# A change to a kernel

A Trainium2 kernel in raw Bass. Each change is traced through the code before it is run; then its result is given, and at the end why.

## The inputs

From the reference program:

~~~python
D_MODEL = 1024
BATCH = 1
SEQ = 512
DEPTH = 1
HEAD_DIM = 64
RWKV_HEADS = 8
RWKV_WIDTH = RWKV_HEADS * HEAD_DIM
DECAY_LORA = 32
AAA_LORA = 32
ATTN_HEADS = 8
ATTN_WIDTH = ATTN_HEADS * HEAD_DIM
MIX_WIDTH = RWKV_WIDTH + ATTN_WIDTH
Q_RANK = 256
KV_RANK = 128
IDX_HEADS = 4
IDX_DIM = 64
TOPK_MAX = 256
Q_BLOCK = 128
NORM_EPS = 1e-6
LN_EPS = 1e-5
GN_EPS = 64e-5
SHIFT_SIZES = [RWKV_WIDTH, RWKV_WIDTH, RWKV_WIDTH, DECAY_LORA, AAA_LORA]
SHIFT_COLS = sum(SHIFT_SIZES)
IN_SIZES = [SHIFT_COLS, RWKV_WIDTH, Q_RANK, KV_RANK, IDX_DIM, IDX_HEADS, ATTN_WIDTH]
IN_COLS = sum(IN_SIZES)
SHIFT_SPLITS = np.cumsum(SHIFT_SIZES)[:-1].tolist()
IN_SPLITS = np.cumsum(IN_SIZES)[:-1].tolist()
D_A = D_MODEL
K_A = 3
D_B = D_MODEL
K_B = 31
N_MEM = 256
N_HEADS = 4
HEAD_DIM_2 = D_MODEL // N_HEADS
D_ATT = N_HEADS * HEAD_DIM_2
N_BRANCH = 3
D_FF = 2816
K_F = 3
EPS = 1e-6
IN_SPLITS_2 = (3 * D_A, 3 * D_A + 2 * D_B, 3 * D_A + 2 * D_B + D_ATT)
_drawn_inputs = setup_inputs
def setup_inputs(seed=0):
    out = dict(first_inputs(seed))
    for name, value in second_inputs(seed + 1).items():
        if name != "x":
            out[name + "_2"] = value
    return out
def setup_inputs(seed=0):
    import zlib
    import numpy as np
    out = dict(_drawn_inputs(seed))
    spreads = {}
    factors = {'k_k': 200.0,
     'gn_b': 5.464,
     'q_norm_g': 4.515,
     'kv_norm_g': 7.221,
     'kidx_g': 4.918,
     'kidx_b': 8.0,
     'norm_mix_g_2': 2.976,
     'norm_mem_g_2': 25.097,
     'b_gate_2': 8.0,
     'conv_b_bias_2': 18.218,
     'ln_b_g_2': 63.256,
     'ln_b_b_2': 64.0,
     'norm_ffn_g_2': 13.893,
     'norm_final_g_2': 22.62,
     'w_up': 2.744,
     'gn_g': 3.164}
    for name, (base, spread) in spreads.items():
        noise = np.random.default_rng([zlib.crc32(name.encode()), seed]).standard_normal(out[name].shape)
        drawn = base * np.exp(spread * noise) if base else spread * noise
        out[name] = __import__('jax').numpy.asarray(drawn.astype(out[name].dtype))
    for name, factor in factors.items():
        out[name] = (out[name] * factor).astype(out[name].dtype)
    return out
~~~

## The kernel

This version passes the check below. Parts that the changes do not touch are left out, as marked.

~~~python
from contextlib import ExitStack
import numpy as np
import concourse.bass as bass
from concourse import mybir
F32 = mybir.dt.float32
F32R = mybir.dt.float32r
ALU = mybir.AluOpType
ACT = mybir.ActivationFunctionType
X_AXIS = mybir.AxisListType.X
P = 128
D = 1024
T = 512
CH = D // P
NT = T // P
# ... lines 15 to 17 left out
MEM = 256
MH = 4
FF = 2816
FC = FF // P
TOPK = 128
KAPPA = float(np.exp(-0.5))
NORM_EPS, LN_EPS, GN_EPS, EPS2 = 1e-6, 1e-5, 64e-5, 1e-6
# ... lines 25 to 27 left out
BANKS = 8
# ... lines 29 to 34 left out
    def add(what, i, pieces, nk=CH, k0=0):
# ... lines 36 to 86 left out
PARAM_AT = {}
_at = 0
for _name, _rows in PARAM_ROWS:
    PARAM_AT[_name] = _at
    _at += _rows
PARAM_COLS = -(-_at // P) * P
# ... lines 93 to 98 left out
def build(nc, dram, out):
# ... lines 100 to 102 left out
    with ctx:
        base = -(-nc.sbuf_base // 32) * 32
        def at(name, offset, shape, dt=F32):
            return nc.alloc_sbuf_tensor_at(name, [P] + shape, dt, offset=base + offset)
        sems = {}
        def sem(name):
            if name not in sems:
                sems[name] = ctx.enter_context(nc.semaphore(name))
            return sems[name]
# ... lines 112 to 114 left out
        x_res = at("x_res", 49152, [CH, T])
        op_hi = at("op_hi", 81920, [CH, T], F32R)
        op_lo = at("op_lo", 98304, [CH, T], F32R)
        ident = at("ident", 114688, [P])
        ones = at("ones", 115200, [P])
        par = at("par", 115712, [PARAM_COLS])
        misc = at("misc", 118272, [128])
        S0 = 118784
        tmp = [at(f"tmp{i}", 124928 + 2176 * i, [544]) for i in range(3)]
        rs = at("rs", 131456, [T])
# ... lines 125 to 173 left out
        kT = [at(f"kT{s}", 32768 + 2048 * s, [T]) for s in range(2)]
# ... lines 175 to 186 left out
        memn_hi = at("memn_hi", R0 + 24576, [CH, MEM], F32R)
        memn_lo = at("memn_lo", R0 + 16384, [CH, MEM], F32R)
        sq_g = at("sq_g", R0 + 32768, [CH, T])
        conv_b = at("conv_b", R0 + 32768, [CH, T])
        work = at("work", R0 + 49152, [CH, T])
        sq2 = at("sq2", R0 + 49152, [CH, T])
# ... lines 193 to 196 left out
        rs_mix = tmp[2][:, 0:T]
# ... lines 198 to 202 left out
        memV = at("memV", R0 + 69632, [2, D])
        merged = at("merged", 65536, [CH, T])
        pad_b = [at(f"pad_b{s}", S0 + 2304 * s, [KB - 1 + T]) for s in range(2)]
        conv_f = [[at("conv_f00", S0, [T]), at("conv_f01", S0 + 2048, [T])], [at("conv_f10", S0 + 4096, [T]), tmp[0]]]
        sig_f = [tmp[1], tmp[2]]
# ... lines 208 to 221 left out
        tok_ki = misc[:, 107:111]
        rs_mem = misc[:, 97:99]
        tok_rs = misc[:, 99:103]
        tok_mix = misc[:, 103:107]
        both_g = misc[:, 107:115]
# ... lines 227 to 232 stand in the diff
            return par[:, c:c + 1]
        full = [sem(f"bank_full{b}") for b in range(BANKS)]
        free = [sem(f"bank_free{b}") for b in range(BANKS)]
        seq = {}
        used = [0] * BANKS
        CONV_BANK = BANKS - 1
        def take(eng, key):
            b, n = seq[key]
            eng.wait_ge(full[b], n + 1)
            return ps[b]
        def evac(ins, key):
            ins.then_inc(free[seq[key][0]], 1)
        def evacuated(eng, key):
            b, n = seq[key]
            eng.wait_ge(free[b], n + 1)
        def filled(eng, key):
            b, n = seq[key]
            eng.wait_ge(full[b], n + 1)
# ... lines 251 to 262 left out
        def _(pe):
            turn, ring = [0], list(range(BANKS))
            def bank(key):
# ... lines 266 to 270 left out
                if used[b] > 1:
                    pe.wait_ge(free[b], used[b] - 1)
                return ps[b]
            def done(ins, key):
                ins.then_inc(full[seq[key][0]], 1)
# ... lines 276 to 280 left out
            def sum_chunks(key, sq, n, width, ready):
                b = bank(key)
                for c in range(n):
                    pe.wait_ge(sem(ready), c + 1)
                    mm = nc.tensor.matmul(b[:, 0:width], ones[:, :], sq[:, c, 0:width], start=c == 0, stop=c == n - 1)
                done(mm, key)
# ... lines 287 to 294 left out
            def token_sums(key, sq):
                b = bank(key)
                for n, c in enumerate((0, CH - 2, CH - 1)):
                    if n:
                        pe.wait_ge(sem("sq_" + key), c + 1)
                    else:
                        pe.wait_ge(sem("summed_" + key), 1)
                    for t in range(NT):
                        mm = nc.tensor.matmul(b[:, t:t + 1], sq[:, c, t * P:t * P + P], ones[:, 0:1], start=n == 0 and t == 0,
                                              stop=n == 2, skip_group_check=True)
                done(mm, key)
            def spread(key, col, b=None):
                if b is None:
                    b = bank(key)
                for t in range(NT):
                    mm = nc.tensor.matmul(b[:, t * P:t * P + P], col[:, t:t + 1].to_broadcast([P, P]), ident[:, :], start=True, stop=True)
                done(mm, key)
# ... lines 312 to 321 left out
            def plain(t):
                return lambda k, width: t[:, k, 0:width]
            def unit_tiles(what, i, xh, xl, width=T, tiles=2, ready=None, branch=None, order=range(CH), between=None):
                u = next_unit(what)
                keys = [(what, i, m) if branch is None else (what, branch, i, m) for m in range(tiles)]
                if ready is None:
                    for m in range(tiles):
                        b = bank(keys[m])
                        done(tile(b, u, m * P, width, xh, xl), keys[m])
                        if m == 0 and between is not None:
                            between()
                else:
                    bs = [bank(key) for key in keys]
                    for n, k in enumerate(order):
                        if callable(ready):
                            ready(k)
                        else:
                            pe.wait_ge(sem(ready), n + 1)
                        for m in range(tiles):
                            mm = tile(bs[m], u, m * P, width, xh, xl, start=n == 0, stop=n == CH - 1, ks=[k])
                            if n == CH - 1:
                                done(mm, keys[m])
                unit_last[u] = keys[-1]
            oh, ol = op_hi, plain(op_lo)
# ... lines 346 to 705 left out
            for c in range(NT):
# ... lines 707 to 748 left out
                if c < NT - 1:
                    for i in range(NI):
                        for odd in range(2):
                            f = P * i + HD * odd
                            mm = nc.tensor.matmul(b[head_rows(odd), i * HD:i * HD + HD], tok_b[:, c, f:f + HD],
                                                  us_t[c % 2][odd][:, i * HD:i * HD + HD], start=False, stop=True,
                                                  skip_group_check=True)
# ... lines 756 to 782 left out
            for i in range(4):
                u = next_unit("vm")
                b = bank(("vm", i))
                for t in range(2):
                    o = b[:, t * 256:t * 256 + 256]
                    for k in range(CH):
                        h, l = memn_hi[:, k, t * P:t * P + P], memn_lo[:, k, t * P:t * P + P]
                        nc.tensor.matmul(o, h, w_hi[u % 2][:, k, :], start=k == 0, stop=False)
                        nc.tensor.matmul(o, h, w_lo[u % 2][:, k, :], start=False, stop=False)
                        mm = nc.tensor.matmul(o, l, w_hi[u % 2][:, k, :], start=False, stop=k == CH - 1)
                done(mm, ("vm", i))
# ... lines 794 to 799 stand in the diff
                if i == 0:
                    for n, k in enumerate(MIX_ORDER):
                        pe.wait_ge(sem("mix_ready"), n + 1)
                        for m in range(2):
                            mm = tile(bs[m], u, m * P, T, oh, ol, start=n == 0, stop=n == CH - 1, ks=[k])
                            if n == CH - 1:
                                done(mm, ("wout", i, m))
                else:
# ... lines 808 to 825 stand in the diff
                for m in range(2):
                    evacuated(pe, ("q2", h, m))
                    evacuated(pe, ("kT", h, m))
                for qt in range(NT):
                    b = bank(("s2", h, qt))
                    for k in range(2):
                        mm = nc.tensor.matmul(b[:, 0:MEM], work[:, 2 * h + k, qt * P:qt * P + P], memK[:, 2 * h + k, :],
# ... lines 833 to 848 left out
            unit_tiles("q2", 0, oh, ol)
            unit_tiles("q2", 1, oh, ol)
            mem_scores(0)
            unit_tiles("q2", 2, oh, ol)
            mem_probs(0)
            mem_scores(1)
            unit_tiles("q2", 3, oh, ol)
# ... lines 856 to 858 left out
            unit_tiles("u", 1, oh, ol)
# ... lines 860 to 862 left out
            unit_tiles("pg", 0, oh, ol, branch=2)
            mem_out(2)
            mem_probs(3)
            unit_tiles("u", 2, oh, ol)
            mem_out(3)
            def gated(branch):
                operand = f"op2_ready{branch}" if branch < 2 else lambda k: evacuated(pe, ("oc", k // 2, k % 2))
# ... lines 870 to 886 stand in the diff
                if i % 2:
                    unit_tiles("u", 6 + i // 2, oh, ol)
            for i in range(8):
                unit_tiles("cv", i, oh, ol)
            gated(0)
            gated(1)
            for i in range(4):
                unit_tiles("wo2", i, merged_hi, plain(merged_lo), ready=None if i else "merged_ready")
            token_sums("f", sq_f)
            pe.wait_ge(sem("tok_f_ready"), 1)
            spread("rs_f", tok_rs)
            for i in range(FC):
                unit_tiles("up", i, oh, ol, ready=None if i else "ffn_ready")
# ... lines 900 to 930 left out
        def _(sp):
            w_d, x_d = dram["w_units"], dram["x"]
            for c in range(0, CH, 2):
                sp.dma_start(w_raw[0][:, c:c + 2, :], w_d[0, :, c:c + 2, :]).then_inc(sem(f"w0_arrived{c // 2}"), 16)
                for n in (c, c + 1):
                    sp.dma_start(x_res[:, n, :], x_d[:, n, :]).then_inc(sem(f"x_arrived{n}"), 16)
            for half in range(2):
                ks = slice(4 * half, 4 * half + 4)
                sp.dma_start(w_raw[1][:, ks, :], w_d[1, :, ks, :]).then_inc(sem(f"w1_arrived{half}"), 16)
            sp.dma_start(par[:, :], dram["params"]).then_inc(sem("par_loaded"), 16)
            def load(u):
                nk, n = units[u][2], unit_cols(u)
                sp.wait_ge(hi_ready, u - 1)
                sp.wait_ge(lo_ready, u - 1)
                sp.dma_start(w_raw[u % 2][:, 0:nk, 0:n], w_d[u, :, 0:nk, 0:n]).then_inc(w_arrived[u % 2], 16)
            for u in range(2, first_phase2_unit):
                load(u)
                if u == 2:
                    sp.dma_start(wqi[:, :, :], dram["w_qidx"]).then_inc(sem("wqi_loaded"), 16)
            sp.wait_ge(hi_ready, first_phase2_unit - 1)
            sp.wait_ge(lo_ready, first_phase2_unit - 1)
            filled(sp, ("ga", 0, 1))
            dw = sem("dsa_w")
            sp.dma_start(wuk[:, :], dram["w_uk"]).then_inc(dw, 16)
            sp.dma_start(wuq[:, :, :], dram["w_uq"]).then_inc(dw, 16)
            sp.dma_start(wuv[:, :], dram["w_uv"]).then_inc(dw, 16)
            evacuated(sp, ("o", NI - 1))
            filled(sp, ("mT", 1))
# ... lines 959 to 969 stand in the diff
        def _(pool):
            steps = [0]
            def step(ins):
                steps[0] += 1
                ins.then_inc(sem("pool_steps"), 1)
# ... lines 975 to 1000 left out
            def split_lo(u):
# ... lines 1002 to 1005 left out
                nc.gpsimd.tensor_tensor(w_lo[u % 2][:, 0:nk, :], w_raw[u % 2][:, 0:nk, :],
                                        w_hi[u % 2][:, 0:nk, :].bitcast(F32), ALU.subtract).then_inc(lo_ready, 1)
            for u in range(FIRST_POOL_UNIT, first_phase2_unit):
                split_lo(u)
            for i in range(NI):
                e_up = tmp[1][:, 0:516].rearrange("p (c t) -> p c t", c=NT)[:, :, 1:P + 1]
# ... lines 1012 to 1017 left out
                filled(pool, ("bonus", i))
# ... lines 1019 to 1025 left out
            filled(pool, ("o", NI - 1))
            nc.gpsimd.memset(inv[:, :, :], 0.0).then_inc(sem("zeroed"), 1)
            for u in range(first_phase2_unit, NU):
                if u == first_phase2_unit:
                    filled(pool, ("yv", NT - 1, 1))
                elif u == first_phase2_unit + 1:
                    for odd in range(2):
# ... lines 1033 to 1041 stand in the diff
            split = [0]
            def split_hi(upto):
                while split[0] <= min(upto, NU - 1):
                    u = split[0]
                    split[0] += 1
# ... lines 1047 to 1053 left out
            def root(t=rs[:, :], done="rs_ready"):
                if done == "rs_ready":
                    roots[0] += 1
                    act.wait_ge(sem("var_ready"), roots[0])
                else:
                    act.wait_ge(sem(done.replace("ready", "var")), 1)
                A(t, t, ACT.Sqrt).then_inc(sem(done), 1)
# ... lines 1061 to 1065 left out
            for c in range(CH):
# ... lines 1067 to 1071 left out
                A(raw_hi[:, c, :], x_res[:, c, :], ACT.Copy, scale=gain[:, c:c + 1]).then_inc(sem("x0_hi"), 1)
            def input_squares(first, last):
                for c in range(first, last):
                    A(sq_x[:, c, :], x_res[:, c, :], ACT.Square).then_inc(sem("sq_x"), 1)
# ... lines 1076 to 1085 left out
            def hi_chunks(which, name):
                for c in range(*which):
                    act.wait_ge(sem(name + "_scaled"), c + 1)
                    A(op_hi[:, c, :], tmp[c % 2][:, 0:T], ACT.Copy).then_inc(sem(name + "_hi"), 1)
            hi_chunks((0, 2), "xn")
            for m in range(2):
                evacuated(act, ("qd", 0, m))
                A(prep[m][:, 0:T], qd[:, m, :], ACT.Square).then_inc(sem("sq_q"), 1)
            hi_chunks((2, 3), "xn")
            evacuated(act, ("kvi", 0, 0))
            A(prep[2][:, 0:T], ckv[:, :], ACT.Square).then_inc(sem("sq_kv"), 1)
# ... lines 1097 to 1102 left out
            A(tmp[2][:, 0:T], prep[3][:, 0:T], ACT.Copy, scale=omm[:, 12:13]).then_inc(sem("unshifted"), 1)
# ... lines 1104 to 1106 left out
            A(prep[3][:, 0:T], kidx[:, :], ACT.Square).then_inc(sem("ki_sq"), 1)
# ... lines 1108 to 1110 left out
            A(tmp[2][0:32, 0:T], tmp[2][0:32, 0:T], ACT.Tanh).then_inc(sem("tanh_ready"), 1)
            split_hi(4)
            def unshifted(key, dst, col):
                A(dst, take(act, key)[:, :], ACT.Copy, scale=omm[:, col:col + 1]).then_inc(sem("unshifted"), 1)
# ... lines 1115 to 1124 left out
            for half in range(2):
# ... lines 1126 to 1140 left out
                for i in (2 * half, 2 * half + 1):
                    evacuated(act, ("k", half, i - 2 * half))
                    A(kk_sq[:, i, :], kt[:, i, :], ACT.Square, scale=pcol("k_k", i)).then_inc(sem("kk_sq"), 1)
# ... lines 1144 to 1150 left out
            def decay_and_rate(i):
# ... lines 1152 to 1157 left out
                A(rs[:, :], prep[1][:, 0:T], ACT.Identity, scale=half_ka[:, i:i + 1], bias=omka[:, i:i + 1]).then_inc(sem("rate_ready"), 1)
            def decays(i):
                act.wait_ge(sem("cum_ready"), i + 1)
                A(tmp[0][:, 0:516], prep[2][:, 0:516], ACT.Exp, scale=-0.5 * KAPPA).then_inc(sem("exps"), 1)
                A(tmp[1][:, 0:516], prep[2][:, 0:516], ACT.Exp, scale=0.5 * KAPPA).then_inc(sem("exps"), 1)
# ... lines 1163 to 1180 left out
            def exps(p):
                for n, (odd, q) in enumerate(TILES):
                    evacuated(act, ("s", p, odd, SCORE_AT[q][0]))
                    t = prob[p % 2][odd][q][:, :]
                    A(t, t, ACT.Exp, bias=negmax[:, n:n + 1], scale=-1.0, accum_out=sums[:, n:n + 1]).then_inc(sem("exp_ready"), 1)
            def probabilities(p):
                act.wait_ge(sem("sums_inverted"), p + 1)
                for n, (odd, q) in enumerate(TILES):
                    t = prob[p % 2][odd][q][:, :]
                    A(t, t, ACT.Copy, scale=rsum[:, n:n + 1]).then_inc(sem("prob_ready"), 1)
# ... lines 1191 to 1265 left out
            for t in range(2):
                A(sq_mem[:, :], mem_tok[:, t, :], ACT.Square, accum_out=rs_mem[:, t:t + 1]).then_inc(sem("mem_sq"), 1)
# ... lines 1268 to 1270 left out
            for t in range(2):
                A(mem_tok[:, t, :], mem_tok[:, t, :], ACT.Copy, scale=rs_mem[:, t:t + 1]).then_inc(sem("mem_scaled"), 1)
# ... lines 1273 to 1281 left out
            for k in range(CH):
                b = take(act, ("memT", k - k % 2))[:, MEM * (k % 2):MEM * (k % 2) + MEM]
                A(memn_hi[:, k, :], b, ACT.Copy, scale=pcol("norm_mem_g_2", k)).then_inc(sem("memn_hi"), 1)
# ... lines 1285 to 1287 left out
            for n in range(2):
                cs = slice(4 * n, 4 * n + 4)
                act.dma_start(x_res[:, cs, :], dram["x"][:, cs, :]).then_inc(sem("x_res_loaded"), 16)
            for i in range(NI):
                evacuated(act, ("gn_mean", i))
                A(sq_gn[:, i, :], y_scan[:, i, :], ACT.Square).then_inc(sem("gn_sq"), 1)
            for i in range(NI):
                A(op_hi[:, NI + i, :], gate_a[:, i, :], ACT.Copy).then_inc(sem("mix_hi"), 1)
            def after_unit():
                nonlocal u
                split_hi(u + 2)
                u += 1
            def mem_values(i):
                b = take(act, ("vm", i))
                evac(A(memV[:, :, 256 * i:256 * i + 256], b[:, :].rearrange("p (t n) -> p t n", t=2), ACT.Copy), ("vm", i))
                after_unit()
            def rwkv_hi(i):
                act.wait_ge(sem("gn_ready"), i + 1)
                A(op_hi[:, i, :], gate_r[:, i, :], ACT.Copy).then_inc(sem("mix_hi"), 1)
# ... lines 1307 to 1309 left out
            mem_values(1)
            mem_values(2)
            rwkv_hi(0)
            rwkv_hi(1)
            mem_values(3)
# ... lines 1315 to 1334 stand in the diff
                evac(A(u_sig, take(act, ("u", i, 1))[:, :], ACT.Sigmoid), ("u", i, 1))
                after_unit()
            def mem_query(i):
                for m in range(2):
                    evac(A(work[:, 2 * i + m, :], take(act, ("q2", i, m))[:, :], ACT.Copy), ("q2", i, m))
                after_unit()
            def mem_exp(h):
                for qt in range(NT):
                    act.wait_ge(sem("max2_ready"), NT * h + qt + 1)
                    if h:
                        filled(act, ("p2T", h - 1, qt))
                    b = take(act, ("s2", h, qt))
                    evac(A(prob2[qt][:, :], b[:, 0:MEM], ACT.Exp, scale=1.0 / 16, bias=negmax[:, qt:qt + 1],
                           accum_out=sums[:, qt:qt + 1]), ("s2", h, qt))
            def gate(branch, i, before):
                for m in range(2):
                    if before is not None:
                        evacuated(act, ("y", *before, m))
                    evac(A(gates[m][:, :], take(act, ("pg", branch, i, m))[:, :], ACT.Sigmoid,
                           bias=pcol("b_gate_2", 8 * branch + 2 * i + m)), ("pg", branch, i, m))
                after_unit()
            u_gate(0)
            evac(A(rs[:, :], take(act, "rs_y")[:, :], ACT.Copy), "rs_y")
# ... lines 1358 to 1364 left out
            u_gate(1)
            mem_exp(3)
            gate(2, 0, None)
            u_gate(2)
            def gate_steps(branch, before):
# ... lines 1370 to 1390 stand in the diff
                    A(tmp[1][:, 0:T], tmp[0][:, 0:T], ACT.Sigmoid, bias=pcol("ln_b_b_2", c)).then_inc(sem("ln_sig"), 1)
            gate_steps(2, None)
            for i in range(4):
                for m in range(2):
                    evac(A(work[:, 2 * i + m, :], take(act, ("gb", i, m))[:, :], ACT.Copy), ("gb", i, m))
                after_unit()
                if i % 2:
                    u_gate(6 + i // 2)
            for i in range(8):
                if i:
                    evacuated(act, ("cv", i - 1, 1))
                evac(A(tmp[0][:, 0:T], take(act, ("cv", i, 0))[:, :], ACT.Copy), ("cv", i, 0))
                filled(act, ("cv", i, 1))
                after_unit()
# ... lines 1405 to 1416 stand in the diff
                    if i >= 2:
                        act.wait_ge(sem("act_ready"), i - 1)
                    A(conv_f[i % 2][m][:, 0:T], take(act, ("up", i, m))[:, :], ACT.Copy,
                      scale=pcol("conv_ffn_w_2", 4 * FC + FC * m + i)).then_inc(sem("tap_ready"), 1)
                after_unit()
                evacuated(act, ("up", i, 0))
                A(sig_f[i % 2][:, 0:T], conv_f[i % 2][0][:, 0:T], ACT.Sigmoid).then_inc(sem("cg_sig"), 1)
            for i in range(4):
                for n in range(3):
                    slot_used(act, u)
                    after_unit()
                for c in (2 * i, 2 * i + 1):
# ... lines 1429 to 1436 stand in the diff
            V = nc.vector
            steps = [0]
            def link(ins):
                steps[0] += 1
                ins.then_inc(sem("dve_steps"), 1)
                dve.wait_ge(sem("dve_steps"), steps[0])
            split = [0]
            def split_lo(upto):
                while split[0] <= min(upto, FIRST_POOL_UNIT - 1):
# ... lines 1446 to 1452 left out
                    V.tensor_tensor(w_lo[u % 2][:, 0:nk, 0:n], w_raw[u % 2][:, 0:nk, 0:n],
                                    w_hi[u % 2][:, 0:nk, 0:n].bitcast(F32), ALU.subtract).then_inc(lo_ready, 1)
            roots = [0]
            def variance(key, width, scale, eps):
                b = take(dve, key)
                evac(V.tensor_scalar(rs[:, 0:width], b[:, 0:width], scale, eps, ALU.mult, ALU.add), key)
                evacuated(dve, key)
                V.reciprocal(rs[:, 0:width], rs[:, 0:width]).then_inc(sem("var_ready"), 1)
                roots[0] += 1
                dve.wait_ge(sem("rs_ready"), roots[0])
            def parts(src, hi, lo, name):
                link(V.tensor_copy(hi, src))
                V.tensor_tensor(lo, src, hi.bitcast(F32), ALU.subtract).then_inc(sem(name), 1)
# ... lines 1466 to 1469 left out
            def scaled_chunk(gain, c, r, name):
                ins = V.scalar_tensor_tensor(tmp[c % 2][:, 0:T], x_res[:, c, :], pcol(gain, c), r[:, :], ALU.mult, ALU.mult)
                ins.then_inc(sem(name + "_scaled"), 1)
                return ins
            def release(key):
                dve.sem_inc(free[seq[key][0]], 1)
            def lo_chunk(c, name):
                dve.wait_ge(sem(name + "_hi"), c + 1)
                V.tensor_tensor(op_lo[:, c, :], tmp[c % 2][:, 0:T], op_hi[:, c, :].bitcast(F32), ALU.subtract)\
                    .then_inc(sem(name + "_ready"), 1)
                dve.wait_ge(sem(name + "_ready"), c + 1)
            def first_lo(u, ks):
                return V.tensor_tensor(w_lo[u][:, ks, :], w_raw[u][:, ks, :], w_hi[u][:, ks, :].bitcast(F32), ALU.subtract)
            def input_sum(first, last):
                for c in range(first, last):
                    dve.wait_ge(sem("sq_x"), c + 1)
                    ins = V.tensor_tensor(sq_x[:, 0, :], sq_x[:, 0, :], sq_x[:, c, :], ALU.add)
# ... lines 1487 to 1490 left out
            for c in range(CH):
# ... lines 1492 to 1495 left out
                V.scalar_tensor_tensor(raw_lo[:, c, :], x_res[:, c, :], gain[:, c:c + 1], raw_hi[:, c, :].bitcast(F32), ALU.mult,
                                       ALU.subtract).then_inc(sem("x0_lo"), 1)
# ... lines 1498 to 1509 left out
            c0 = PARAM_AT["mu_r"]
            link(V.tensor_scalar(omm, par[:, c0:c0 + 13], -1.0, 1.0, ALU.mult, ALU.add))
            c0 = PARAM_AT["k_a"]
# ... lines 1513 to 1515 left out
            V.tensor_scalar(omka, par[:, c0:c0 + 4], -0.5, 1.0, ALU.mult, ALU.add).then_inc(sem("derived"), 1)
            dve.wait_ge(sem("derived"), 1)
            split_lo(2)
            def token_root(key, t, scale, eps, name):
                evac(V.tensor_scalar(t, take(dve, key)[:, 0:NT], scale, eps, ALU.mult, ALU.add), key)
                evacuated(dve, key)
                V.reciprocal(t, t).then_inc(sem(name + "_var"), 1)
# ... lines 1523 to 1541 left out
            V.tensor_tensor(prep[3][:, 0:T], take(dve, ("wa", 0, 0))[:, :], rs[:, :], ALU.mult).then_inc(sem("wa_scaled"), 1)
# ... lines 1543 to 1557 left out
            for m in range(2):
                evacuated(dve, ("qd", 0, m))
                ins = V.scalar_tensor_tensor(qd[:, m, :], qd[:, m, :], pcol("q_norm_g", m), b[:, :], ALU.mult, ALU.mult)
# ... lines 1561 to 1568 left out
            def index_keys():
# ... lines 1570 to 1573 left out
                V.tensor_scalar(kidx[:, :], kidx[:, :], pcol("kidx_b"), None, ALU.add).then_inc(sem("kidx_ready"), 1)
# ... lines 1575 to 1579 left out
            def index_scores(qt):
                w = P * (qt + 1)
                s = score[:, qt, 0:w]
                for h in range(4):
# ... lines 1584 to 1586 left out
                    if h:
                        ins = V.scalar_tensor_tensor(s, r, wi, s, ALU.mult, ALU.add)
# ... lines 1589 to 1673 left out
            V.reciprocal(kk_tok[:, :], kk_tok[:, :]).then_inc(sem("kk_tok_ready"), 1)
# ... lines 1675 to 1707 left out
            def probs(p):
                dve.wait_ge(sem("exp_ready"), 2 * NT * (p + 1))
                V.reciprocal(rsum[:, :], sums[:, :]).then_inc(sem("sums_inverted"), 1)
# ... lines 1711 to 1802 left out
            V.reciprocal(rs_mem, rs_mem).then_inc(sem("var_ready"), 1)
# ... lines 1804 to 1808 left out
            for c in range(NT):
# ... lines 1810 to 1817 left out
                if c < NT - 1:
# ... lines 1819 to 1823 left out
                    ins = V.tensor_tensor(state[(c + 1) % 2][:, :, :], b, f.unsqueeze(2).to_broadcast([P, NI, HD]), ALU.mult)
# ... lines 1825 to 1827 left out
            for k in range(CH):
                b = take(dve, ("memT", k - k % 2))[:, MEM * (k % 2):MEM * (k % 2) + MEM]
                dve.wait_ge(sem("memn_hi"), k - k % 2 + 2)
                ins = V.scalar_tensor_tensor(memn_lo[:, k, :], b, pcol("norm_mem_g_2", k), memn_hi[:, k, :].bitcast(F32),
# ... lines 1832 to 1846 left out
            V.reciprocal(gn_tok[:, :], gn_tok[:, :]).then_inc(sem("gn_tok_var"), 1)
# ... lines 1848 to 1864 left out
            def residual(what, i):
                for m in range(2):
                    b = take(dve, (what, i, m))
                    x = x_res[:, 2 * i + m, :]
# ... lines 1869 to 1872 left out
            def sum_squares(key, sq, i):
                dve.wait_ge(sem("sq_" + key), 2 * i + 2)
                for c in (2 * i, 2 * i + 1):
                    if c:
                        ins = V.tensor_tensor(sq[:, 0, :], sq[:, 0, :], sq[:, c, :], ALU.add)
                        if c == CH - 3:
                            ins.then_inc(sem("summed_" + key), 1)
                        else:
                            link(ins)
            def token_variance(key, scale, eps):
                b = take(dve, key)
                ins = V.tensor_scalar(tok_rs, b[:, 0:NT], scale, eps, ALU.mult, ALU.add)
                evac(ins, key)
# ... lines 1886 to 1904 stand in the diff
            V.tensor_tensor(tok_mix, tok_mix, tok_rs, ALU.mult).then_inc(sem("tok_both_ready"), 1)
# ... lines 1906 to 1916 stand in the diff
                    x = x_res[:, c, :]
                    link(V.scalar_tensor_tensor(x, x, pcol("final_g", c), rs[:, :], ALU.mult, ALU.mult))
            for i in range(4):
# ... lines 1920 to 1926 stand in the diff
            taps = [0]
            def conv_taps(n):
                for _ in range(n):
                    i, k = divmod(taps[0], KB)
                    if i == CH:
                        return
                    taps[0] += 1
                    pad, y = pad_b[i % 2], ps[CONV_BANK][:, :]
                    if k == 0:
                        evacuated(dve, ("u", i, 0))
                        if i:
                            dve.wait_ge(sem("conv_ready"), i)
                        else:
                            dve.wait_ge(free[CONV_BANK], used[CONV_BANK])
                        ins = V.tensor_scalar(y, pad[:, 0:T], pcol("conv_b_w_2", i), pcol("conv_b_bias_2", i), ALU.mult, ALU.add)
                    else:
                        to = conv_b[:, i, :] if k == KB - 1 else y
                        ins = V.scalar_tensor_tensor(to, pad[:, k:k + T], pcol("conv_b_w_2", 8 * k + i), y, ALU.mult, ALU.add)
                    if k < KB - 1:
                        link(ins)
                    else:
                        ins.then_inc(sem("conv_ready"), 1)
            def u_input(i):
# ... lines 1950 to 1953 left out
                if i >= 2:
                    dve.wait_ge(sem("conv_ready"), i - 1)
# ... lines 1956 to 1971 left out
            def mem_out(h):
                for d in range(2):
# ... lines 1974 to 1976 left out
                    ins = V.tensor_tensor(op2_lo[:, 2 * h + d, :], b[:, :], hi.bitcast(F32), ALU.subtract)
# ... lines 1978 to 1996 left out
            u_input(2)
            mem_out(3)
            def gate_steps(branch):
                for i in range(4):
# ... lines 2001 to 2009 stand in the diff
                        if branch == 2:
                            evac(V.tensor_tensor(mg, b[:, :], gates[m][:, :], ALU.mult), ("y", branch, i, m))
                        else:
                            evac(V.tensor_tensor(tmp[2][:, 0:T], b[:, :], gates[m][:, :], ALU.mult), ("y", branch, i, m))
                            evacuated(dve, ("y", branch, i, m))
                            link(V.tensor_tensor(mg, mg, tmp[2][:, 0:T], ALU.add))
# ... lines 2016 to 2024 left out
                        conv_taps(KB * CH)
                    if branch == 0 and i == 1:
                        b = take(dve, "ln_mean")
                        for c in range(CH):
# ... lines 2029 to 2038 stand in the diff
                        .then_inc(sem("ln_scaled"), 1)
                    dve.wait_ge(sem("ln_sig"), c + 1)
                    link(V.scalar_tensor_tensor(conv_b[:, c, :], tmp[0][:, 0:T], pcol("ln_b_b_2", c), tmp[1][:, 0:T], ALU.add, ALU.mult))
            def conv3(dst, pad, weights, first, stride):
                link(V.tensor_scalar(dst, pad[:, 0:T], pcol(weights, first), None, ALU.mult))
                link(V.scalar_tensor_tensor(dst, pad[:, 1:1 + T], pcol(weights, first + stride), dst, ALU.mult, ALU.add))
                return V.scalar_tensor_tensor(dst, pad[:, 2:2 + T], pcol(weights, first + 2 * stride), dst, ALU.mult, ALU.add)
# ... lines 2046 to 2053 left out
            link(V.memset(pad_a[:, 0:KA - 1], 0.0))
            for i in range(8):
                evacuated(dve, ("cv", i, 0))
                evac(V.tensor_tensor(pad_a[:, KA - 1:KA - 1 + T], take(dve, ("cv", i, 1))[:, :], tmp[0][:, 0:T], ALU.mult), ("cv", i, 1))
                evacuated(dve, ("cv", i, 1))
                evacuated(dve, ("gb", i // 2, i % 2))
                link(conv3(tmp[1][:, 0:T], pad_a, "conv_a_w_2", i, 8))
                link(V.tensor_tensor(tmp[1][:, 0:T], tmp[1][:, 0:T], work[:, i, :], ALU.mult))
                parts(tmp[1][:, 0:T], op2_hi[:, i, :], op2_lo[:, i, :], "op2_ready0")
# ... lines 2063 to 2074 left out
            token_variance("f", 1.0 / D, EPS2).then_inc(sem("tok_f_var"), 1)
# ... lines 2076 to 2081 left out
            release("rs_f")
            for i in range(FC):
                for m in range(2):
                    b, y = take(dve, ("up", i, m)), conv_f[i % 2][m]
                    dve.wait_ge(sem("tap_ready"), 2 * i + m + 1)
                    for back in (1, 2):
                        w = pcol("conv_ffn_w_2", 2 * FC * (2 - back) + FC * m + i)
                        ins = V.scalar_tensor_tensor(y[:, back:T], b[:, 0:T - back], w, y[:, back:T], ALU.mult, ALU.add)
                        if back == 1:
                            link(ins)
# ... lines 2092 to 2094 left out
                link(V.tensor_tensor(g, g, y[0][:, 0:T], ALU.mult))
                evacuated(dve, ("up", i, 1))
                link(V.tensor_tensor(g, g, y[1][:, 0:T], ALU.mult))
                lo = act_lo[:, i, :] if i < 16 else act_lo2[:, i - 16, :]
                parts(g, act_hi[:, i, :], lo, "act_ready")
            for i in range(4):
                if i:
                    sum_squares("fin", sq3, i - 1)
                residual("down", i)
            for i in range(4):
                for m in range(2):
# ... lines 2106 to 2112 stand in the diff
    cols = np.zeros((PARAM_COLS, P), np.float32)
    for name, n in PARAM_ROWS:
        at = PARAM_AT[name]
        if name.startswith("mu_"):
            j = ("mu_r", "mu_k", "mu_v", "mu_wa").index(name)
# ... lines 2118 to 2126 left out
def unit_blocks(inputs):
    units = weight_units()
    blocks = np.zeros((len(units), P, CH, 256), np.float32)
    for u, (_, _, nk, pieces) in enumerate(units):
        for at, w, col, n, k0 in pieces:
# ... lines 2132 to 2159 left out
~~~

## The check

Each version is built for the chip and then run in the instruction-level simulator with its race detector on. The run must end, and the outputs must be finite and agree with the reference within bounds. A version can fail by a data race, a semaphore race, a deadlock, NaN or inf, wrong values, a read of memory that it has not written, or a refusal by the build. The simulator fills memory that was never written with NaN and refuses most reads of bytes that still belong to an earlier tile.

## Change 1, to the kernel above

~~~diff
--- before.py
+++ after.py
@@ -227,6 +227,8 @@
         half_wa = misc[:, 115:123]
         half_ka = misc[:, 123:127]
         dec = misc[:, 65:81]
+        sum_cols = at("sum_cols", S0 + 5888, [CH, 2])
+        MIX_BANKS = (BANKS - 2, BANKS - 3)
         ps = [ctx.enter_context(nc.psum_tensor(f"bank{b}", [P, T], F32)) for b in range(BANKS)]
         def pcol(name, i=0):
             c = PARAM_AT[name] + i
@@ -794,6 +796,18 @@
                 unit_last[u] = ("vm", i)
                 if i == 0:
                     deviations_spread()
+            ring.remove(CONV_BANK)
+            seq["y"] = CONV_BANK, used[CONV_BANK]
+            used[CONV_BANK] += 1
+            pe.wait_ge(free[CONV_BANK], used[CONV_BANK] - 1)
+            pe.wait_ge(sem("sum_cols_ready"), 2)
+            def input_sums(c):
+                pe.wait_ge(sem("sq_y"), c + 1)
+                for t in range(NT):
+                    mm = nc.tensor.matmul(ps[CONV_BANK][:, 2 * t:2 * t + 2], sq2[:, c, t * P:t * P + P], sum_cols[:, c, :],
+                                          start=c == 0 and t == 0, stop=c == CH - 1, skip_group_check=True)
+                if c == CH - 1:
+                    done(mm, "y")
             for i in range(4):
                 u = next_unit("wout")
                 bs = [bank(("wout", i, m)) for m in range(2)]
@@ -808,18 +822,25 @@
                     for m in range(2):
                         done(tile(bs[m], u, m * P, T, oh, ol), ("wout", i, m))
                 unit_last[u] = ("wout", i, 1)
-            token_sums("y", sq2)
-            token_sums("yg", sq_g)
+                if i:
+                    input_sums(2 * i - 2)
+                    input_sums(2 * i - 1)
+            input_sums(CH - 2)
+            input_sums(CH - 1)
+            for s, b in enumerate(MIX_BANKS):
+                ring.remove(b)
+                seq[("mix", s)] = b, used[b]
+                used[b] += 1
+            def mix_spread():
+                pe.wait_ge(sem("tok_both_ready"), 1)
+                seq["rs_mix"] = CONV_BANK, used[CONV_BANK]
+                used[CONV_BANK] += 1
+                pe.wait_ge(free[CONV_BANK], used[CONV_BANK] - 1)
+                spread("rs_mix", tok_mix, ps[CONV_BANK])
             for i in range(4):
-                unit_tiles("kT", i, memn_hi, plain(memn_lo), MEM)
-                if i == 0:
-                    pe.wait_ge(sem("tok_both_ready"), 1)
-                    ring.remove(CONV_BANK)
-                    seq["rs_mix"] = CONV_BANK, used[CONV_BANK]
-                    used[CONV_BANK] += 1
-                    pe.wait_ge(free[CONV_BANK], used[CONV_BANK] - 1)
-                    spread("rs_mix", tok_mix, ps[CONV_BANK])
+                unit_tiles("kT", i, memn_hi, plain(memn_lo), MEM, between=None if i else mix_spread)
             unit_tiles("u", 0, oh, ol, ready="mixn_ready")
+            ring.extend(MIX_BANKS)
             spread("rs_y", tok_rs)
             mh, ml = op2_hi, plain(op2_lo)
             def mem_scores(h):
@@ -870,17 +891,17 @@
                 for i in range(4):
                     if branch < 2 or i:
                         unit_tiles("pg", i, oh, ol, branch=branch)
-                    unit_tiles("y", i, mh, ml, branch=branch, ready=None if i else operand)
-                    if branch == 2 and i:
-                        unit_tiles("u", 2 + i, oh, ol)
-                    if branch == 0 and i == 1:
-                        sum_chunks("ln_mean", conv_b, CH, T, "conv_ready")
                     if branch == 0 and i == 2:
                         b = bank("ln_var")
                         for c in range(0, CH, 2):
                             pe.wait_ge(sem("paired_ln"), c // 2 + 1)
                             mm = nc.tensor.matmul(b[:, :], ones[:, :], sq2[:, c, :], start=c == 0, stop=c == CH - 2)
                         done(mm, "ln_var")
+                    unit_tiles("y", i, mh, ml, branch=branch, ready=None if i else operand)
+                    if branch == 2 and i:
+                        unit_tiles("u", 2 + i, oh, ol)
+                    if branch == 0 and i == 1:
+                        sum_chunks("ln_mean", conv_b, CH, T, "conv_ready")
             gated(2)
             for i in range(4):
                 unit_tiles("gb", i, oh, ol)
@@ -959,11 +980,11 @@
             sp.dma_start(mem_tok[:, :, :], dram["mem_2"][0].rearrange("(t p) d -> p t d", p=P)).then_inc(sem("mem_loaded"), 16)
             for u in range(first_phase2_unit, NU):
                 load(u)
-            for c in (2, 3, 4, 0, 5, 6, 1, 7):
-                if c < 2:
-                    sp.wait_ge(sem("fin_pool"), c + 1)
+            for c in (1, 2, 3, 4, 5, 0, 6, 7):
+                if c == 0:
+                    sp.wait_ge(sem("fin_pool"), 1)
                 else:
-                    sp.wait_ge(sem("fin_ready"), c - 1)
+                    sp.wait_ge(sem("fin_ready"), c)
                 sp.dma_start(out[:, c, :], x_res[:, c, :]).then_inc(sem("stored"), 16)
             sp.wait_ge(sem("stored"), 16 * CH)
         @block.gpsimd
@@ -1033,9 +1054,8 @@
                         evacuated(pool, ("scan_x", NT - 1, odd))
                 split_lo(u)
             pool.wait_ge(sem("rs_fin_copied"), 1)
-            for c in range(2):
-                pool.wait_ge(sem("fin_gained"), c + 1)
-                nc.gpsimd.tensor_tensor(x_res[:, c, :], x_res[:, c, :], rs[:, :], ALU.mult).then_inc(sem("fin_pool"), 1)
+            pool.wait_ge(sem("fin_gained"), 1)
+            nc.gpsimd.tensor_tensor(x_res[:, 0, :], x_res[:, 0, :], rs[:, :], ALU.mult).then_inc(sem("fin_pool"), 1)
         @block.scalar
         def _(act):
             A = nc.scalar.activation
@@ -1315,20 +1335,24 @@
             rwkv_hi(2)
             rwkv_hi(3)
             for i in range(4):
-                filled(act, ("wout", i, 1))
-                after_unit()
+                if i < 3:
+                    filled(act, ("wout", i, 1))
+                    after_unit()
                 for c in (2 * i, 2 * i + 1):
                     evacuated(act, ("wout", i, c % 2))
                     A(sq2[:, c, :], x_res[:, c, :], ACT.Square).then_inc(sem("sq_y"), 1)
-                    A(sq_g[:, c, :], x_res[:, c, :], ACT.Square, scale=pcol("final_g", c)).then_inc(sem("sq_yg"), 1)
+            filled(act, ("wout", 3, 1))
             root(misc[:, 99:107], "tok_mix_ready")
+            after_unit()
+            def mixed_hi(c):
+                act.wait_ge(sem("mixn_scaled"), c + 1)
+                A(op_hi[:, c, :], ps[MIX_BANKS[c % 2]][:, :], ACT.Copy).then_inc(sem("mixn_hi"), 1)
             for i in range(4):
                 for m in range(2):
                     evac(A(memK[:, 2 * i + m, :], take(act, ("kT", i, m))[:, 0:MEM], ACT.Copy), ("kT", i, m))
                 after_unit()
-                if i:
-                    hi_chunks(((0, 1), (1, 3), (3, 5))[i - 1], "mixn")
-            hi_chunks((5, CH), "mixn")
+                mixed_hi(2 * i)
+                mixed_hi(2 * i + 1)
             def u_gate(i):
                 if i:
                     evacuated(act, ("u", i - 1, 0))
@@ -1370,21 +1394,21 @@
                 for i in range(4):
                     if branch < 2 or i:
                         gate(branch, i, (branch, i - 1) if i else before)
+                    if branch == 0 and i == 2:
+                        root()
+                        ln_sigmoids(0, 2)
                     if branch == 0 and i == 3:
-                        ln_sigmoids(2, 5)
+                        ln_sigmoids(6, CH)
                     filled(act, ("y", branch, i, 1))
                     after_unit()
-                    if branch == 0 and i == 3:
-                        ln_sigmoids(5, CH)
+                    if branch == 0 and i == 2:
+                        ln_sigmoids(2, 6)
                     if branch == 2 and i:
                         u_gate(2 + i)
                     if branch == 0 and i == 1:
                         evacuated(act, "ln_mean")
                         for c in range(CH):
                             A(sq2[:, c, :], conv_b[:, c, :], ACT.Square).then_inc(sem("sq_ln"), 1)
-                    if branch == 0 and i == 2:
-                        root()
-                        ln_sigmoids(0, 2)
             def ln_sigmoids(first, last):
                 for c in range(first, last):
                     act.wait_ge(sem("ln_scaled"), c + 1)
@@ -1405,12 +1429,15 @@
             gate_steps(0, (2, 3))
             gate_steps(1, (0, 3))
             for i in range(4):
-                filled(act, ("wo2", i, 1))
-                after_unit()
+                if i < 3:
+                    filled(act, ("wo2", i, 1))
+                    after_unit()
                 for c in (2 * i, 2 * i + 1):
                     evacuated(act, ("wo2", i, c % 2))
                     A(sq_f[:, c, :], x_res[:, c, :], ACT.Square).then_inc(sem("sq_f"), 1)
+            filled(act, ("wo2", 3, 1))
             root(tok_rs, "tok_f_ready")
+            after_unit()
             hi_chunks((0, CH), "ffn")
             for i in range(FC):
                 for m in range(2):
@@ -1429,8 +1456,7 @@
                     evacuated(act, ("down", i, c % 2))
                     A(sq3[:, c, :], x_res[:, c, :], ACT.Square).then_inc(sem("sq_fin"), 1)
             root(tok_rs, "tok_fin_ready")
-            for c in range(2):
-                A(x_res[:, c, :], x_res[:, c, :], ACT.Copy, scale=pcol("norm_final_g_2", c)).then_inc(sem("fin_gained"), 1)
+            A(x_res[:, 0, :], x_res[:, 0, :], ACT.Copy, scale=pcol("norm_final_g_2", 0)).then_inc(sem("fin_gained"), 1)
             A(rs[:, :], take(act, "rs_fin2")[:, :], ACT.Copy).then_inc(sem("rs_fin_copied"), 1)
         @block.vector
         def _(dve):
@@ -1886,19 +1912,20 @@
                 evacuated(dve, key)
                 return V.reciprocal(tok_rs, tok_rs)
             for i in range(4):
-                if i:
-                    sum_squares("y", sq2, i - 1)
-                    sum_squares("yg", sq_g, i - 1)
-                else:
+                if i == 0:
+                    c0 = PARAM_AT["final_g"]
+                    V.memset(sum_cols[:, :, 0], 1.0).then_inc(sem("sum_cols_ready"), 1)
+                    V.tensor_tensor(sum_cols[:, :, 1], par[:, c0:c0 + CH], par[:, c0:c0 + CH], ALU.mult).then_inc(sem("sum_cols_ready"), 1)
                     dve.wait_ge(sem("x_res_loaded"), 32)
                 residual("wout", i)
             for i in range(4):
                 for m in range(2):
                     evacuated(dve, ("wout", i, m))
-            link(token_variance("y", 1.0 / D, NORM_EPS))
-            b = take(dve, "yg")
-            evac(V.tensor_tensor(tok_mix, b[:, 0:NT], tok_rs, ALU.mult), "yg")
-            evacuated(dve, "yg")
+            b = take(dve, "y")[:, 0:2 * NT].rearrange("p (t n) -> p n t", n=2)
+            link(V.tensor_scalar(tok_rs, b[:, 0, :], 1.0 / D, NORM_EPS, ALU.mult, ALU.add))
+            link(V.reciprocal(tok_rs, tok_rs))
+            evac(V.tensor_tensor(tok_mix, b[:, 1, :], tok_rs, ALU.mult), "y")
+            evacuated(dve, "y")
             link(V.tensor_scalar(tok_mix, tok_mix, 1.0 / D, EPS2, ALU.mult, ALU.add))
             V.reciprocal(tok_mix, tok_mix).then_inc(sem("tok_mix_var"), 1)
             dve.wait_ge(sem("tok_mix_ready"), 1)
@@ -1906,11 +1933,19 @@
             c0, c1 = PARAM_AT["final_g"], PARAM_AT["norm_mix_g_2"]
             link(V.tensor_tensor(both_g, par[:, c0:c0 + CH], par[:, c1:c1 + CH], ALU.mult))
             r_mix = take(dve, "rs_mix")
+            def mixed_lo(c):
+                dve.wait_ge(sem("mixn_hi"), c + 1)
+                V.tensor_tensor(op_lo[:, c, :], ps[MIX_BANKS[c % 2]][:, :], op_hi[:, c, :].bitcast(F32), ALU.subtract)\
+                    .then_inc(sem("mixn_ready"), 1)
+                dve.wait_ge(sem("mixn_ready"), c + 1)
             def mix_norm(c):
-                ins = V.scalar_tensor_tensor(tmp[c % 2][:, 0:T], x_res[:, c, :], both_g[:, c:c + 1], r_mix[:, :], ALU.mult, ALU.mult)
-                ins.then_inc(sem("mixn_scaled"), 1)
+                if c < 2:
+                    b, n = seq[("mix", c)]
+                    dve.wait_ge(free[b], n)
+                V.scalar_tensor_tensor(ps[MIX_BANKS[c % 2]][:, :], x_res[:, c, :], both_g[:, c:c + 1], r_mix[:, :], ALU.mult, ALU.mult)\
+                    .then_inc(sem("mixn_scaled"), 1)
                 if c:
-                    lo_chunk(c - 1, "mixn")
+                    mixed_lo(c - 1)
             def normed_residual(first, last):
                 evacuated(dve, "rs_y")
                 for c in range(first, last):
@@ -1920,7 +1955,9 @@
                 mix_norm(i)
             for i in range(4, CH):
                 mix_norm(i)
-            lo_chunk(CH - 1, "mixn")
+            mixed_lo(CH - 1)
+            for s in range(2):
+                release(("mix", s))
             release("rs_mix")
             for s_ in range(2):
                 link(V.memset(pad_b[s_][:, 0:KB - 1], 0.0))
@@ -2001,9 +2038,12 @@
                     if branch == 0 and i == 2:
                         for c in range(NI):
                             pair_squares("ln", sq2, c)
+                        variance("ln_var", T, 1.0 / D, EPS2)
                     if branch == 0 and i == 3:
-                        ln_silu(2, 5)
+                        ln_silu(6, CH)
                     for m in range(2):
+                        if branch == 0 and i == 2:
+                            ln_silu(m, m + 1)
                         evacuated(dve, ("pg", branch, i, m))
                         b = take(dve, ("y", branch, i, m))
                         mg = merged[:, 2 * i + m, :]
@@ -2029,10 +2069,7 @@
                             ins = V.scalar_tensor_tensor(conv_b[:, c, :], b[:, :], -1.0 / D, conv_b[:, c, :], ALU.mult, ALU.add)
                         evac(ins, "ln_mean")
                     if branch == 0 and i == 2:
-                        variance("ln_var", T, 1.0 / D, EPS2)
-                        ln_silu(0, 2)
-                    if branch == 0 and i == 3:
-                        ln_silu(5, CH)
+                        ln_silu(2, 6)
             def ln_silu(first, last):
                 for c in range(first, last):
                     V.scalar_tensor_tensor(tmp[0][:, 0:T], conv_b[:, c, :], pcol("ln_b_g_2", c), rs[:, :], ALU.mult, ALU.mult)\
@@ -2106,7 +2143,7 @@
                     evacuated(dve, ("down", i, m))
             token_variance("fin", 1.0 / D, EPS2).then_inc(sem("tok_fin_var"), 1)
             r_fin = take(dve, "rs_fin")
-            for c in range(2, CH):
+            for c in range(1, CH):
                 V.scalar_tensor_tensor(x_res[:, c, :], x_res[:, c, :], pcol("norm_final_g_2", c), r_fin[:, :], ALU.mult, ALU.mult)\
                     .then_inc(sem("fin_ready"), 1)
 def parameter_columns(inputs):
~~~

### Trace

1. The hunks, in order.
 - `sum_cols` (64 B at S0+5888) and `MIX_BANKS = (6, 5)` are new.
 - PE takes bank 7 out of the ring early for key `"y"`, waits `sum_cols_ready` >= 2, and defines `input_sums`.
 - The sums are interleaved with `wout`. Banks 6 and 5 leave the ring under keys `("mix", s)`, `mix_spread` runs inside kT 0, and `ring.extend(MIX_BANKS)` follows `u` 0.
 - PE: `ln_var` moves before `y` 2.
 - SP, Pool, ACT and DVE tail: chunk 1 of the final norm moves from Pool to DVE.
 - ACT: the `sq_yg` squares go, the roots move ahead of `after_unit`, and `mixed_hi` reads PSUM.
 - ACT and DVE: the LayerNorm sigmoid/silu chunks are regrouped 0-1, 2-5, 6-7.
 - DVE: `sum_cols` is built, variances come from bank 7, and `mixed_lo`/`mix_norm` go through banks 6 and 5. Then `release(("mix", s))`.

2. `sum_cols` bytes: 118784+5888 = 124672 to 124736, below `tmp[0]` at 124928. `pad_b[1]` ends at S0+4472. `conv_f10` covers S0+4096 to S0+6144, but it is first written in the FFN, long after `input_sums`. Other tenants of S0 stand in lines left out. The memset and the product write different columns and each increments `sum_cols_ready`, which PE awaits at 2.
 Can that wait deadlock? DVE reaches the two writes before `residual("wout", 0)`, so it needs no `wout` result. `deviations_spread` was issued earlier, in `vm` 0. No cycle shows.

3. `input_sums`: stationary `sq2[:, c, 128 tokens]`, moving `[128, 2]`, output columns 2t and 2t+1. Only c=0, t=0 starts. The Trainium skill's PSUM page says that a first matmul clears the bits of the whole 2 KiB bank, and later ones overwrite clear elements and add to set ones. So t=1 to 3 at c=0 overwrite and c=1 to 7 accumulate. Column 0 sums x² and column 1 sums x²g², equal to the old `sq_yg`. `sq_y` is awaited at c+1, from 1 to 8. Bank 7 was waited for through `free[CONV_BANK]`, and `done(mm, "y")` increments `full[7]` once for its one increment of `used[7]`.

4. DVE variance: `"p (t n) -> p n t"` gives four values for each n. Each instruction has one PSUM input. The links order the `tok_rs` steps, and `evacuated(dve, "y")` orders the read of `tok_mix`. ACT issues all eight squares before `root(..., "tok_mix_ready")`, so the root needs nothing from after itself. kT 0's weights were split by the `after_unit` of `wout` 2, so moving the fourth `after_unit` later does not hold up kT 0. PE waits `tok_both_ready` between its two tiles while ACT is at the root, ahead of `take(kT)`. That chain runs forward.

5. Data order in the mix banks. c=0 writes bank 6 and c=1 writes bank 5. `mixed_lo(0)` waits `mixn_hi` >= 1, reads bank 6 and waits `mixn_ready` >= 1 before c=2 writes bank 6 again. c=7 writes bank 5 after `mixed_lo(5)` finished. ACT reads chunk c only after `mixn_scaled` >= c+1, and DVE's reading of that bank follows ACT's increment, so the accesses do not collide. While ACT reads chunk c, DVE may write chunk c+1 in the other bank. The outputs are fp32 and the second stream input of each lo step is SBUF. The first write waits `free[b] >= n`, which covers the n earlier tenants.

6. Now the counters of banks 6 and 5. PE does `seq[("mix", s)] = b, used[b]` and `used[b] += 1`. Let n be `used[6]` before this. The entry is (6, n), and `used[6]` becomes n+1.
 - `free[6]`: n earlier evacuations plus `release(("mix", 0))` make n+1.
 - `full[6]`: n earlier `done` calls. Who makes the one for the mix tenancy? `done` is the printed place that increments `full`, and no matmul carries a mix key. `mix_norm` increments only `mixn_scaled`, `mixed_lo` only `mixn_ready`, `mixed_hi` only `mixn_hi`, and `release` only `free`. The full diff adds no increment of `full` for these keys. So `full[6]` stays at n.

7. Next tenant of bank 6 after `ring.extend(MIX_BANKS)`. `bank(key)` partly stands in lines left out. Its printed end waits `free[b] >= used[b] - 1`, so `used` must have grown to n+2 there; the wait is `free[6] >= n+1`, which is met. The key's entry is then (6, n+1), by the same counting that `"y"` and `"rs_mix"` use. PE fills the bank and `done` brings `full[6]` to n+1. The consumer runs `take`: `eng.wait_ge(full[b], n + 1)` with its index n+1, so it wants `full[6] >= n+2`. The value is n+1.
 Could a later fill supply the missing one? The tenant after that makes PE wait `free[6] >= n+2`, which only the stuck consumer's evacuation gives. PE waits for the consumer and the consumer for PE. Bank 5 has the same arithmetic.

8. Does any later key land on these banks? The ring then has seven banks, and `rs_y`, `q2`, `s2`, `u`, `pg` and many more follow. A rotation over the ring reaches both soon. The contrast with bank 7 is clear: `"y"` and `"rs_mix"` each have a `done` beside their increment of `used`, and the convolution on bank 7 never increments `used`.

9. Remaining places. PE issues `ln_var` after `pg` 2 and before `y` 2. DVE does the pair sums and `variance` before taking `y` 2, and ACT's `root()` comes before `filled(y 2)`. ln chunk counts match: 0, 1, then 2 to 5, then 6 and 7 on both engines, with `tmp[2]` separate from `tmp[0]` and `tmp[1]`. The final stores wait `fin_ready >= c` for chunks 1 to 7, seven increments, and chunk 0 waits `fin_pool >= 1`. These close.

10. Weighing: the data paths seem ordered and the arithmetic equivalent. The one fault is that each mix tenancy raises `used` and `free` but never `full`, so every later consumer of bank 6 or 5 waits for one more fill than will have happened. This does not depend on timing. The only reservation is the unprinted middle of `bank`. The forecast is a hang soon after the mix norm, when the first consumer reaches a returned bank.

Verdict before the run: it deadlocks (chance of passing: 6 in 100).

### Result

The version deadlocked.

~~~text
DeadlockException: Deadlock detected!
simulate(): machine quiescent with 20 timeline(s) still parked — deadlock:
  core 0 I-11253: parked on SemWait { wait: SyncWait { sync_type: semaphore, id: 104, ant_name: Some("bank_full4"), wait_mode: sem_ge_imm, wait_value: Some(37), wait_reg: None }, receive_overhead_ns: 7 }
  core 0 I-3220: parked on SemWait { wait: SyncWait { sync_type: semaphore, id: 108, ant_name: Some("bank_free0"), wait_mode: sem_ge_imm, wait_value: Some(38), wait_reg: None }, receive_overhead_ns: 12 }
  core 0 I-7871: parked on SemWait { wait: SyncWait { sync_type: semaphore, id: 118, ant_name: Some("w_hi_ready"), wait_mode: sem_ge_imm, wait_value: Some(29), wait_reg: None }, receive_overhead_ns: 0 }
[cut]
~~~

## Trying a fix

Step 6's missing fill. The cut message shows no bank 5 or 6; `bank_full4` at 37, `bank_free0` at 38 and `w_hi_ready` at 29 are likely waits behind that consumer. Repair: balanced counters. Dropping the mix `used` and `free` increments suffices, since PE's `mixn_ready` wait orders reuse.

~~~diff
--- before.py
+++ after.py
@@ -831,5 +831,4 @@
                 ring.remove(b)
                 seq[("mix", s)] = b, used[b]
-                used[b] += 1
             def mix_spread():
                 pe.wait_ge(sem("tok_both_ready"), 1)
@@ -1957,6 +1956,4 @@
                 mix_norm(i)
             mixed_lo(CH - 1)
-            for s in range(2):
-                release(("mix", s))
             release("rs_mix")
             for s_ in range(2):
~~~

With n earlier tenants, `used`, `full` and `free` of banks 5 and 6 all stay at n, so the next `take` wants n + 1 and gets it. `u` 0 awaits `mixn_ready` at 8 before either bank returns to the ring, after the last mix reads. The new risk is losing the release as a guard; that wait covers it. Hidden tenants of `sum_cols` or the regrouped LayerNorm steps could still fail. Chance of passing: 86 in 100.

The patched version passed the check.

The pass confirms that banks 5 and 6 can be lent without counting the tenancy. That cures the fault: no order is added and nothing of the change is given up, and the increments of `used` and of `free` go together, so neither edit is proven alone. The pass does not show which consumer was stuck; the try's reading of the printed waits rests on left-out lines and is marked likely. The patched version was not run on a chip.

## Why change 1 failed

The deciding rule is index against fills, and it comes from the code: `take` waits for one fill more than the index in `seq`, so every increment of `used` needs one increment of `full`. Before the change the mix norm went through `tmp`, and banks 5 and 6 had only tenants that PE filled with a `done`. A chip would hang too, since the Trainium skill's page on debugging hangs names unsatisfiable semaphore waits as a cause (not run).

The trace in hindsight. Steps 6 and 7 decided it, and their numbers hold when recounted. Step 7 rests partly on the left-out middle of `bank`; the patched version, which changes just this accounting, supports that reading. Step 7 places PE's wait at the tenant of bank 6 after the next one, while the message prints a wait on `bank_free0`, likely PE or another engine stopping earlier behind the same stuck consumer. The patched version settles the doubts on data order in step 5, on `sum_cols` in step 2 and on the LayerNorm regrouping in step 9 as far as the simulator goes.

To carry over. When a change lends a ring bank to engines that fill it without PE, count that tenancy's increments of `used`, `full` and `free` together, then compute the wait of the next consumer of the bank. If the tenancy is left out of all three, find the other semaphore that holds PE back until the borrowers are done.
